# A change to a kernel

A Trainium2 kernel in raw Bass for eight cores. Each change is traced through the code before it is run; then its result is given, and at the end why.

## The inputs

From the reference program:

~~~python
D_MODEL = 1024
BATCH = 8
SEQ = 8192
DEPTH = 4
DEC_BATCH = 32
DEC_SEQ = 64
PAST_LEN = 4096
CHUNK = 64
E_CONV = 1024
G_CONV = 8
E_SGU = 1024
G_SGU = 8
SGU_HEAD = E_SGU // G_SGU
SGU_CHUNK = 128
CONV_W = 3
MIX_WIDTH = E_CONV + E_SGU
IN_COLS = 4 * E_CONV + 3 * E_SGU
EPS = 1e-6
kernel_name = "hymba_shortconv_sgu_streaming_step"
def setup_inputs(seed: int = 0) -> dict:
    key = jax.random.key(seed)
    ks = jax.random.split(key, 16)
    f32 = jnp.float32
    nrm = lambda k, shape, s: jax.random.normal(k, shape, f32) * s
    return {
        "x_prompt": nrm(ks[0], (BATCH, SEQ, D_MODEL), 1.0),
        "x_sample": nrm(ks[1], (DEC_BATCH, DEC_SEQ, D_MODEL), 1.0),
        "state_conv": nrm(ks[2], (DEPTH, DEC_BATCH, CONV_W - 1, E_CONV), 1.0),
        "norm_g": 1.0 + nrm(ks[3], (DEPTH, D_MODEL), 0.02),
        "w_in": nrm(ks[4], (DEPTH, D_MODEL, IN_COLS), D_MODEL ** -0.5),
        "conv_w": nrm(ks[5], (DEPTH, CONV_W, E_CONV), CONV_W ** -0.5),
        "sg_ln_g": 1.0 + nrm(ks[6], (DEPTH, E_SGU), 0.02),
        "sg_ln_b": nrm(ks[7], (DEPTH, E_SGU), 0.02),
        "sg_w": nrm(ks[8], (DEPTH, G_SGU, SGU_CHUNK, SGU_CHUNK), 0.5 * SGU_CHUNK ** -0.5),
        "sg_b": 1.0 + nrm(ks[9], (DEPTH, G_SGU, SGU_CHUNK), 0.1),
        "out_g_conv": 1.0 + nrm(ks[10], (DEPTH, E_CONV), 0.02),
        "out_g_sgu": 1.0 + nrm(ks[11], (DEPTH, E_SGU), 0.02),
        "w_out": nrm(ks[12], (DEPTH, MIX_WIDTH, D_MODEL), 0.5 * MIX_WIDTH ** -0.5),
        "final_g": 1.0 + nrm(ks[13], (D_MODEL,), 0.02),
    }
~~~

## The kernel

This version passes the check below. Parts that the changes do not touch are left out, as marked.

~~~python
import numpy as np
from contextlib import ExitStack
import concourse.bass as bass
import concourse.mybir as mybir
from concourse.bass_utils import run_bass_kernel_spmd
F32 = mybir.dt.float32
BF16 = mybir.dt.bfloat16
F16 = mybir.dt.float16
AF = mybir.ActivationFunctionType
ALU = mybir.AluOpType
D = 1024
DEPTH = 4
EPS = 1e-6
N_CORES = 8
# ... lines 15 to 17 left out
HT = 384
T = 2 * HT
NTB = 6
NSLOT = 8
NPAIR = 28
NOUT = 5
NUNIT = NPAIR + NOUT
# ... lines 25 to 31 stand in the diff
        self.last = {}
        self.dmas = []
    def __call__(self, *parts):
        return [(self, p) for p in parts]
    def note(self, eng, i, is_dma):
        if is_dma:
            self.dmas.append(i)
        else:
            self.last[eng] = i
    def users(self):
        got = set(self.last.values()) | set(self.dmas)
        return got if got else set(self.prev)
class Prog:
    ENGS = ("pe", "act", "dve", "pool", "sp")
# ... lines 46 to 52 left out
    def add(self, eng, fn, reads=(), writes=(), dma=None, ndma=1):
        i = len(self.ops)
        deps = set()
        for r in list(reads) + list(writes):
            if isinstance(r, tuple):
                deps |= r[0].prev
                r[0].note(eng, i, dma is not None)
        for r in reads:
            if r in self.lw:
                deps.add(self.lw[r])
        for w in writes:
            if w in self.lw:
                deps.add(self.lw[w])
            deps.update(self.rd.get(w, ()))
        deps.discard(i)
        for r in reads:
            self.rd.setdefault(r, []).append(i)
        for w in writes:
            self.lw[w] = i
            self.rd[w] = []
        op = dict(id=i, eng=eng, fn=fn, deps=deps, dma=dma, sig=None, need=False,
                  pos=len(self.eng_ops[eng]))
        if dma is not None:
            dma = dma + ("@sw" if eng == "pool" else "@hw")
            op["dma"] = dma
            self.dma_cnt[dma] = self.dma_cnt.get(dma, 0) + ndma
            op["sig"] = (dma, 16 * self.dma_cnt[dma])
        self.ops.append(op)
        self.eng_ops[eng].append(op)
        return i
    def finalize(self):
        for op in self.ops:
            waits = []
            for d in sorted(op["deps"]):
# ... lines 87 to 90 left out
                waits.append(d)
# ... lines 92 to 102 left out
    def emit(self, nc, sems):
        def run(e):
            def body(eng):
                waited = {}
                for op in self.eng_ops[e]:
# ... lines 108 to 114 left out
                    if op["dma"] is not None:
                        for ins in r:
                            ins.then_inc(sems[op["dma"]], 16)
                    elif op["need"]:
                        r.then_inc(sems[("eng", e)], 1)
# ... lines 120 to 129 left out
def build_nc(NT=64, DEPTH=DEPTH):
    nc = bass.Bass("TRN2", target_bir_lowering=False)
    def din(name, shape):
        return nc.dram_tensor(name, list(shape), F32, kind="ExternalInput").ap()
    def dout(name, shape):
        return nc.dram_tensor(name, list(shape), F32, kind="ExternalOutput").ap()
    TS = NSEQ_S * LS
    NBLK = NT + TS // 128
    NTI = NBLK // NTB
# ... lines 139 to 141 left out
    scd = din("sc", [128, DEPTH * 8 * 8])
    wd = din("wu", [DEPTH, NPAIR, 128, 2048])
    wod = din("wo", [DEPTH, 128, 32 * 512])
    cstd = din("cst", [128, C_TOT])
    gnd = din("gn", [2, D])
    sgwd = din("sg_w", [DEPTH, 128, 8, 128])
    sgbd = din("sg_b", [DEPTH, 1024])
    lngd = din("sg_ln_g", [DEPTH, D])
    lnbd = din("sg_ln_b", [DEPTH, D])
    yp = dout("yp", [NT * 128, D])
    ys = dout("ys", [TS, D])
    ncp = dout("ncp", [128, DEPTH * 8 * 2])
    ncs = dout("ncs", [128, DEPTH * 8 * 8])
    nvo = dout("nv", [DEPTH, TS, D])
    wsc = nc.dram_tensor("wsc", [DEPTH, NPAIR, 128, UW], F16, kind="Internal").ap()
    wos = nc.dram_tensor("wos", [DEPTH, 128, 32 * 512], BF16, kind="Internal").ap()
    xsc = nc.dram_tensor("xsc", [NBLK * 128, D], F32, kind="Internal").ap()
    xnsc = nc.dram_tensor("xnsc", [NBLK * 128, D], F16, kind="Internal").ap()
    cur = [(nc.sbuf_base + 63) // 64 * 64]
    def sb(name, shape, dtype, at=None):
        nbytes = int(np.prod(shape[1:])) * (4 if dtype == F32 else 2)
        off = cur[0] if at is None else at
        if at is None:
# ... lines 165 to 180 stand in the diff
    sq_at = cur[0]
    SQ = sb("sq", [128, NSQ, 2, T], BF16)
    SQH = sb("sqh", [128, NSQ, 2 * T], F16, at=sq_at)
# ... lines 184 to 190 stand in the diff
    GN = sb("gnb", [128, 1024], F32)
    BNST = sb("bnst", [128, NTB, 2, 6], F32)
    MV = sb("mv", [128, NTB, 4], F32)
    RS = sb("rs", [128, 2, 8], F32)
    MH = sb("mh", [128, 8], F32)
    SS = sb("ss", [128, 8], F32)
    FT = sb("ft", [128, NF, 2 * FW], F32)
    assert cur[0] <= nc.sbuf_top, (cur[0], nc.sbuf_top)
    nc.alloc_sbuf_tensor("arena", [128, (cur[0] - nc.sbuf_base + 3) // 4], F32)
    PS = nc.alloc_psum_tensor("bank", [128, 8, 512], F32)[:]
    P = Prog()
    f_free = [(i, frozenset()) for i in range(NF)]
    def falloc():
        i, prev = f_free.pop(0)
        return Buf(i, FT[:, i, :], prev)
    def ffree(b):
        f_free.append((b.idx, frozenset(b.users())))
    def pv(b, off=0, n=T):
        return b.ap.rearrange("p (c t) -> p c t", c=2)[:, :, off:off + n]
    def rsqrt(ap, n, res):
        P.add("pool", lambda eng: eng.tensor_scalar(out=ap, in0=ap, scalar1=EPS, scalar2=None, op0=ALU.add),
              reads=[res], writes=[res])
        P.add("pool", lambda eng: eng.tensor_tensor(out=ap, in0=ap, in1=MH[:, 0:n], op=ALU.pow),
              reads=[res, "mh"], writes=[res])
    def cc(col):
        return CST[:, col:col + 1]
    steps = [(l, t) for l in range(DEPTH) for t in range(NTI)]
    NS = len(steps)
# ... lines 219 to 221 left out
    def out_chunks(u):
        c0 = (u - NPAIR) * 7
# ... lines 224 to 231 left out
    def emit_wload(n):
# ... lines 233 to 242 left out
        c0, nch = out_chunks(u)
# ... lines 244 to 249 left out
    def first_unit(n):
        u, sl = n, n % NSLOT
        if u < NPAIR:
            combos(WR[:, sl, :], wres(sl))
            P.add("sp", lambda eng: [eng.dma_start(out=wsc[0, u], in_=WR[:, sl, :])], reads=wres(sl),
                  writes=[f"wsc0_{u}"], dma=f"wst{sl}")
        else:
            c0, nch = out_chunks(u)
            P.add("sp", lambda eng: [eng.dma_start(out=wos[0, :, c0 * 512:(c0 + nch) * 512], in_=WRB[:, sl, 0:nch * 512])],
                  reads=wres(sl), writes=[f"wos0_{u}"], dma=f"wst{sl}")
    def raw_upto(n):
        while raw_next[0] < min(n, NUNIT):
# ... lines 262 to 266 left out
    prep = dict(layer=None, todo=[], pend=[], n=0)
    def prep_begin(l):
        prep.update(layer=l, todo=list(range(NPAIR)), pend=[])
    def prep_gain():
        l = prep["layer"]
        if l is None or not prep["pend"] or prep["pend"][0][2]:
# ... lines 273 to 287 stand in the diff
        if l is None:
            return
        if prep["pend"]:
            u, k, _ = prep["pend"].pop(0)
            res = [f"st{k}_{p}" for p in range(7)]
            combos(ST[:, k, :], res)
            P.add("sp", lambda eng, u=u, k=k: [eng.dma_start(out=wsc[l, u], in_=ST[:, k, :])], reads=res,
                  writes=[f"wsc{l}_{u}"], dma=f"stst{k}")
    def prep_fetch():
        l = prep["layer"]
        if l is not None and prep["todo"] and len(prep["pend"]) < NST:
            u = prep["todo"].pop(0)
            k = prep["n"] % NST
            prep["n"] += 1
# ... lines 302 to 310 stand in the diff
        c0, nch = out_chunks(u)
        P.add("pool", lambda eng: [eng.dma_start(out=wos[l, :, c0 * 512:(c0 + nch) * 512], in_=wod[l, :, c0 * 512:(c0 + nch) * 512])],
              writes=[f"wos{l}_{u}"], dma=f"wo{u}")
    def layer_loads(l):
        par = l % 2
        P.add("pool", lambda eng: [eng.dma_start(out=WMT[:, par, :, :], in_=sgwd[l])], writes=[f"wmt{par}"], dma=f"wmtl{par}")
    def bias_load(l):
        P.add("pool", lambda eng: [eng.dma_start(out=GBP, in_=sgbd[l:l + 1, :].broadcast_to([128, 1024]))],
              writes=["gbp"], dma="gbpl")
    def layer_prep(l):
        par = l % 2
        P.add("dve", lambda eng: eng.memset(WMT[64:128, par, :, 0:64], 0.0), reads=[f"wmt{par}"], writes=[f"wmt{par}"])
        for h in range(2):
            b = 6 + h
            P.add("pe", lambda eng, b=b, h=h: eng.matmul(
                PS[:, b, :], ONE1, WMT[:, par, h * 4:(h + 1) * 4, :], start=True, stop=True),
                reads=[f"wmt{par}", "one"], writes=[f"ps{b}"])
            for gi in range(4):
                g = h * 4 + gi
                P.add("dve", lambda eng, b=b, g=g, gi=gi: eng.scalar_tensor_tensor(
                    out=GBP[:, g * 128:(g + 1) * 128], in0=PS[:, b, gi * 128:(gi + 1) * 128],
                    scalar=cc(C_LNB + l * 8 + g), in1=GBP[:, g * 128:(g + 1) * 128], op0=ALU.mult, op1=ALU.add),
                    reads=[f"ps{b}", "cst", "gbp"], writes=[f"gbp"])
    def sample_loads(l):
        P.add("pool", lambda eng: [
            eng.dma_start(out=WMS[0:64, :, 0:64], in_=sgwd[l, 0:64, :, 0:64]),
            eng.dma_start(out=WMS[64:128, :, 64:128], in_=sgwd[l, 0:64, :, 0:64])],
            writes=["wms"], dma="wmsl", ndma=2)
    def gain_load(l, eng="pool"):
        P.add(eng, lambda eng: [eng.dma_start(out=GN, in_=gnd[l:l + 1, :].broadcast_to([128, 1024]))],
              writes=["gn"], dma="gnl")
    def src_rows(gb):
        return xp[gb * 128:(gb + 1) * 128, :] if gb < NT else xs[(gb - NT) * 128:(gb - NT + 1) * 128, :]
    def dst_rows(gb):
        return yp[gb * 128:(gb + 1) * 128, :] if gb < NT else ys[(gb - NT) * 128:(gb - NT + 1) * 128, :]
    def x_load(l, gb, eng="sp"):
        b = falloc()
        src = src_rows(gb) if l == 0 else xsc[gb * 128:(gb + 1) * 128, :]
        P.add(eng, lambda eng: [eng.dma_start(out=b.ap[:, 0:1024], in_=src)], reads=[f"xd{gb}"] if l else [],
              writes=b(0), dma=f"fl{b.idx}{eng}")
# ... lines 351 to 359 stand in the diff
        xap = b.ap[:, 0:1024]
        tap, tres = xt(k)
        P.add("act", lambda eng: eng.activation(out=tap, in_=xap, func=AF.Square, scale=1.0 / 32.0,
                                                accum_out=SS[:, si:si + 1]),
              reads=b(0), writes=tres + [f"ss{si}"])
        rsqrt(SS[:, si:si + 1], 1, f"ss{si}")
        return si
    def rms_gain(b, k, si, last=False):
        xap = b.ap[:, 0:1024]
        tap, tres = xt(k)
        out = xap if last else tap
# ... lines 371 to 385 stand in the diff
            P.add("sp", lambda eng, hf=hf: [eng.dma_start_transpose(
                out=XN[:, 2 * hf:2 * hf + 2, :, :].rearrange("p a k t -> p (a k) t"),
                in_=xnsc[r0 + hf * HT:r0 + (hf + 1) * HT, :])],
                reads=[f"xnd{t * NTB + hf * 3 + i}" for i in range(3)], writes=[f"xn{2 * hf}", f"xn{2 * hf + 1}"], dma=f"xnl{hf}")
    def xn_combos():
        for o, a, b, op in ((4, 2, 3, ALU.add), (2, 0, 2, ALU.subtract), (5, 4, 0, ALU.subtract), (6, 1, 5, ALU.subtract)):
            P.add("dve", lambda eng, o=o, a=a, b=b, op=op: eng.tensor_tensor(
                out=XN[:, o, :, :], in0=XN[:, a, :, :], in1=XN[:, b, :, :], op=op),
                reads=[f"xn{a}", f"xn{b}"], writes=[f"xn{o}"])
# ... lines 395 to 398 left out
    def product(it, p, bank, start):
        xo, wp = OPERAND[p]
        if it.kind == "v":
            i, sls = it.i, it.slots
            def mm(eng):
                ins = None
                for k in range(4):
                    ins = eng.matmul(PS[:, bank, :], XN[:, xo, k, i * 128:(i + 1) * 128], WR[:, sls[k], wp * 512:(wp + 1) * 512],
# ... lines 407 to 409 left out
        else:
            sl = it.slot
            def mm(eng):
                ins = None
                for k in range(4):
                    ins = eng.matmul(PS[:, bank, 0:HT], WR[:, sl, wp * 512 + k * 128:wp * 512 + (k + 1) * 128], XN[:, xo, k, :],
# ... lines 416 to 427 left out
        it.x, it.y, it.z = 3 * k, 3 * k + 1, 3 * k + 2
        it.n = 512 if it.kind == "v" else HT
        it.s = falloc()
# ... lines 431 to 454 left out
    def rest(it):
# ... lines 456 to 459 left out
        if it.kind == "v":
            it.d1, it.d2 = falloc(), falloc()
            out1 = it.d1.ap[:, 0:1024].rearrange("p (c t) -> p c t", c=2)
            it.out2, res1, it.res2 = it.d2.ap[:, 512:1024], it.d1(0), it.d2(1)
        else:
            it.d = falloc()
# ... lines 466 to 468 left out
        yz, y = PS[:, it.y:it.y + 2, 0:n], it.y
        s12 = it.s.ap[:, 0:2 * n].rearrange("p (c t) -> p c t", c=2)
        P.add("dve", lambda eng: eng.tensor_tensor(out=out1, in0=yz, in1=s12, op=ALU.add),
              reads=[f"ps{y}", f"ps{y + 1}"] + it.s(0, 1), writes=res1)
    carry = []
    def do_step(s):
        l, t = steps[s]
        par = l % 2
        ubase = s * NUNIT
# ... lines 478 to 484 stand in the diff
            if s == 0:
                raw_upto(u)
        items = []
        for i in range(3):
            it = Item()
            it.kind, it.i, it.slots = "v", i, [slot(k) for k in range(4)]
            it.release = [ubase + k for k in range(4)] if i == 2 else []
            it.need = 4
            items.append(it)
        for m in range(4):
            for q in range(4):
# ... lines 496 to 499 left out
                items.append(it)
# ... lines 501 to 507 left out
        def ln(it, which):
            b = it.d1 if which == 0 else it.d2
            tb = it.i + 3 * which
            gb = gb0 + tb
            rr = b(0) if which == 0 else b(0, 1)
            mvr = f"mv{tb}"
            for half in range(2):
                P.add("dve", lambda eng, half=half: eng.bn_stats(BNST[:, tb, half, :], b.ap[:, half * 512:(half + 1) * 512]),
                      reads=rr, writes=[f"bnst{tb}_{half}"])
            P.add("dve", lambda eng: eng.bn_aggr(MV[:, tb, 0:2], BNST[:, tb, :, :]),
                  reads=[f"bnst{tb}_0", f"bnst{tb}_1"], writes=[mvr])
            rsqrt(MV[:, tb, 1:2], 1, mvr)
            P.add("pool", lambda eng: eng.tensor_scalar(
                out=MV[:, tb, 2:3], in0=MV[:, tb, 0:1], scalar1=MV[:, tb, 1:2], scalar2=-1.0, op0=ALU.mult, op1=ALU.mult),
                reads=[mvr], writes=[mvr])
        def ln_apply(it, which):
            b = it.d1 if which == 0 else it.d2
            tb = it.i + 3 * which
            gb = gb0 + tb
            rr = b(0) if which == 0 else b(0, 1)
            mvr = f"mv{tb}"
            P.add("act", lambda eng: eng.activation(
                out=VN[:, tb, :], in_=b.ap[:, 0:1024], func=AF.Identity, scale=MV[:, tb, 1:2], bias=MV[:, tb, 2:3]),
                reads=rr + [mvr], writes=[f"vn{tb}"])
            if gb >= NT:
                P.add("act", lambda eng: eng.activation(
                    out=b.ap[:, 0:1024], in_=b.ap[:, 0:1024], func=AF.Identity, scale=MV[:, tb, 1:2], bias=MV[:, tb, 2:3]),
# ... lines 535 to 542 stand in the diff
        A = {}
        def a_gate_in(m):
            h, c = A[m]["h"], A[m]["c"]
            if mixed:
                ch = falloc()
                hv = pv(h)
                cv = pv(c)
                o = pv(ch, 0, FW)
                P.add("dve", lambda eng: eng.tensor_tensor(out=o[:, :, 2:514], in0=cv[:, :, 0:512], in1=hv[:, :, 0:512], op=ALU.mult),
                      reads=h(0, 1, 2, 3) + c(0, 1, 2, 3), writes=ch(0))
                for i in range(2):
                    P.add("dve", lambda eng, i=i: eng.tensor_tensor(
                        out=o[:, i, 514:778].rearrange("p (s c) -> p s c", s=NSEQ_S)[:, :, 2:66],
                        in0=cv[:, i, 512:768].rearrange("p (s c) -> p s c", s=NSEQ_S),
                        in1=hv[:, i, 512:768].rearrange("p (s c) -> p s c", s=NSEQ_S), op=ALU.mult),
                        reads=h(0, 1, 2, 3) + c(0, 1, 2, 3), writes=ch(1 + i))
                P.add("pool", lambda eng: eng.tensor_copy(o[:, :, 0:2], PST[:, l, 2 * m:2 * m + 2, :]), reads=[f"pst{l}_{m}"], writes=ch(3))
                for i in range(2):
                    c0 = (l * 8 + 2 * m + i) * 8
                    P.add("pool", lambda eng, i=i, c0=c0: eng.tensor_copy(
                        o[:, i, 514:778].rearrange("p (s c) -> p s c", s=NSEQ_S)[:, :, 0:2],
                        SST[:, c0:c0 + 8].rearrange("p (s r) -> p s r", s=NSEQ_S)), reads=["sst"], writes=ch(4 + i))
# ... lines 565 to 587 left out
        def a_tap(m, i):
            if i == 0:
                A[m]["acc"] = falloc()
            acc, ch = A[m]["acc"], A[m]["ch"]
# ... lines 592 to 597 left out
        def a_conv(m, i):
            acc, ch = A[m]["acc"], A[m]["ch"]
# ... lines 600 to 609 left out
        def gate(x, y):
            P.add("dve", lambda eng: eng.tensor_tensor(out=pv(y), in0=pv(x), in1=pv(y), op=ALU.mult),
                  reads=x(0, 1, 2, 3) + y(0, 1, 2, 3), writes=y(0, 1, 2, 3))
            ffree(x)
# ... lines 614 to 616 left out
        def square(y, k, i):
            P.add("act", lambda eng: eng.activation(out=SQ[:, k, i, :], in_=pv(y)[:, i, :], func=AF.Square),
                  reads=y(2 * i, 2 * i + 1), writes=[f"sq{k}_{i}"])
        def ycat(y, z, j, col):
            for i in (1, 0):
                P.add("dve", lambda eng, i=i: eng.scalar_tensor_tensor(
                    out=YC[:, j + i, :], in0=pv(y)[:, i, :], scalar=cc(col + i), in1=pv(z)[:, i, :], op0=ALU.mult, op1=ALU.mult),
                    reads=y(0, 1, 2, 3) + z(0, 1, 2, 3) + ["cst"], writes=[f"yc{j + i}"])
            ffree(y)
            ffree(z)
        def sq_add(m, base):
            k = [(base + i) % 4 for i in range(4)]
            for a, b in {1: ((0, 1),), 3: ((2, 3), (0, 2))}.get(m, ()):
                a, b = k[a], k[b]
                P.add("dve", lambda eng, a=a, b=b: eng.tensor_tensor(out=SQ[:, a, :, :], in0=SQ[:, a, :, :], in1=SQ[:, b, :, :], op=ALU.add),
                      reads=[f"sq{x}_{i}" for x in (a, b) for i in range(2)], writes=[f"sq{a}_0", f"sq{a}_1"])
            if m == 3:
# ... lines 634 to 648 stand in the diff
        def mix_mm(g):
            for hf, tbs in ((0, (0, 1, 2, 3)), (1, (4, 5))):
                def mm(eng, hf=hf, tbs=tbs):
                    ins = None
                    for tb in tbs:
                        wm = WMS[:, g, :] if gb0 + tb >= NT else WMT[:, par, g, :]
                        ins = eng.matmul(PS[:, 6 + hf, (tb % 4) * 128:(tb % 4 + 1) * 128], VN[:, tb, g * 128:(g + 1) * 128], wm,
                                         start=True, stop=True)
                    return ins
                P.add("pe", mm, reads=[f"vn{tb}" for tb in tbs] + [f"wmt{par}"] + (["wms"] if mixed else []),
                      writes=[f"ps{6 + hf}"])
        def mix_out(m, i):
            g = 2 * m + i
            if i == 0:
                B[m]["m"] = falloc()
# ... lines 664 to 666 left out
            def stt(out, in0, in1, rb):
                P.add("dve", lambda eng: eng.scalar_tensor_tensor(
                    out=out, in0=in0, scalar=cc(C_LNG + l * 8 + g), in1=in1, op0=ALU.mult, op1=ALU.add),
                    reads=rb + ["gbp", "cst"], writes=mb(2 * i, 2 * i + 1))
            bank = PS[:, 6:8, :].rearrange("p a c -> p (a c)")
            if not mixed:
                stt(o.rearrange("p (b t) -> p b t", b=6), bank[:, 0:768].rearrange("p (b t) -> p b t", b=6),
                    gp.unsqueeze(1).broadcast_to([128, 6, 128]), ["ps6", "ps7"])
            else:
                stt(o[:, 0:512].rearrange("p (b t) -> p b t", b=4), bank[:, 0:512].rearrange("p (b t) -> p b t", b=4),
                    gp.unsqueeze(1).broadcast_to([128, 4, 128]), ["ps6"])
                stt(o[:, 512:768].rearrange("p (b t) -> p b t", b=4), bank[:, 512:768].rearrange("p (b t) -> p b t", b=4),
# ... lines 679 to 720 stand in the diff
                if it.i == 2:
                    apply_next(0)
                elif it.i == 1 and carry:
                    carry.pop(0)()
            elif it.kind == "a":
                if m == 0 and it.q < 2:
                    apply_next(2 + 2 * it.q)
                elif it.q == 0:
                    silu(A[m - 1]["z"], 1)
                elif it.q == 1:
                    square(A[m - 1]["acc"], m - 1, 0)
                elif it.q == 3:
                    a_tap(m, 0)
            elif it.q == 0:
                silu(A[3]["z"] if m == 0 else B[m - 1]["z"], 1)
            elif m == 0:
# ... lines 737 to 739 left out
        def act_second(it):
            m = it.m
            if it.kind == "v":
                if it.i == 2:
                    apply_next(1)
                elif it.i == 0 and carry:
                    carry.pop(0)()
            elif it.kind == "a":
                if m == 0 and it.q < 2:
                    apply_next(3 + 2 * it.q)
                elif it.q == 0:
                    silu(A[m - 1]["z"], 0)
# ... lines 752 to 758 stand in the diff
                silu(A[3]["z"] if m == 0 else B[m - 1]["z"], 0)
            elif m == 0:
                square(A[3]["acc"], 3, 1)
            else:
                square(B[m - 1]["m"], m, 1)
        def vec_early(it):
# ... lines 765 to 767 left out
            elif it.kind == "a" and it.q == 0:
# ... lines 769 to 773 left out
            elif it.kind == "b" and it.q == 0:
# ... lines 775 to 777 left out
                    gate(A[3]["b"], A[3]["acc"])
                else:
                    B[m] = {}
                    gate(B[m - 1]["u"], B[m - 1]["m"])
        def vec(it):
            m = it.m
# ... lines 784 to 825 stand in the diff
                    ycat(B[m - 1]["m"], B[m - 1]["z"], 8 + 2 * (m - 1), C_OGB + l * 8 + 2 * (m - 1))
        for it in items:
            if it.kind == "v":
                it.m = None
        prev = None
        for it in items:
            need(min(it.need + 2, NPAIR))
# ... lines 833 to 835 left out
            if prev is not None:
                last_sum(prev)
            vec_early(it)
            act_first(it)
            if prev is not None:
                last_product(prev)
            if it.kind == "a" and it.m == 0 and it.q == 0 and t == 0:
# ... lines 843 to 850 stand in the diff
            act_second(it)
            if it.kind == "a":
                A.setdefault(it.m, {})
            vec(it)
            rest(it)
            if it.kind == "a":
                A[it.m]["hcbz"[it.q]] = it.d
            elif it.kind == "b":
# ... lines 859 to 861 left out
        if t == 0 and l + 1 < DEPTH:
            prep_begin(l + 1)
        X = {}
        obank = [6, 7] + [3 - prev.x + i for i in range(3)] + [prev.x + i for i in range(3)]
        on = [0]
        blocks = [(h, 3 * g + i) for g in range(2) for h in range(2) for i in range(3)]
        obk = {}
        def o_mm(i, part):
            h, tb = blocks[i]
            bank = obank[on[0] % 8]
            on[0] += 1
            obk[(i, part)] = bank
            cs = [h * 16 + part * 8 + kk for kk in range(8)]
            def mm(eng):
                ins = None
                for kk, c in enumerate(cs):
                    sl = slot(NPAIR + c // 7)
                    ins = eng.matmul(PS[:, bank, :], YC[:, part * 8 + kk, tb * 128:(tb + 1) * 128],
                                     WRB[:, sl, (c % 7) * 512:(c % 7 + 1) * 512], start=(kk == 0), stop=(kk == 7))
                return ins
            P.add("pe", mm, reads=[f"yc{part * 8 + kk}" for kk in range(8)] +
                  sorted({f"w{slot(NPAIR + c // 7)}_{c % 7}" for c in cs}), writes=[f"ps{bank}"])
        def evac(i, part):
            h, tb = blocks[i]
            bank = obk[(i, part)]
            b = X[tb]
            xh = b.ap[:, h * 512:(h + 1) * 512]
            P.add("dve", lambda eng: eng.scalar_tensor_tensor(
                out=xh, in0=PS[:, bank, :], scalar=RS[:, part, tb:tb + 1], in1=xh, op0=ALU.mult, op1=ALU.add),
                reads=[f"ps{bank}", f"rs{part}"] + b(0), writes=b(0))
# ... lines 892 to 923 stand in the diff
            jobs.append((i, 1))
            if i + LEAD < 12:
                jobs.append((i + LEAD, 0))
        last_use = {}
        for jn, (i, part) in enumerate(jobs):
            for kk in range(8):
                last_use[NPAIR + (blocks[i][0] * 16 + part * 8 + kk) // 7] = jn
        for tb in range(4):
            X[tb] = x_load(l, gb0 + tb)
        for jn, (i, part) in enumerate(jobs):
            o_mm(i, part)
            for u in range(NPAIR, NUNIT):
                if last_use[u] == jn:
                    release_unit(ubase + u)
            if jn == 0:
# ... lines 939 to 945 left out
                    square(B[3]["m"], 0, k)
                ycat(B[3]["m"], B[3]["z"], 14, C_OGB + l * 8 + 6)
                sq_add(2, 1)
                sq_add(3, 1)
                for tb in range(4, NTB):
# ... lines 951 to 978 stand in the diff
            while carry:
                carry.pop(0)()
        if l + 1 < DEPTH:
            if t < NOUT:
                per = 1 if NTI >= NOUT else NOUT
                for u in range(t * per, min(NOUT, (t + 1) * per)):
                    cast_out(l + 1, NPAIR + u)
            if t == NTI - 2:
                layer_loads(l + 1)
            if mixed:
                assert not prep["todo"] and not prep["pend"]
# ... lines 990 to 993 left out
    def pre_out(tb):
        b, k, si = xb[tb]
        rms_gain(b, k, si)
        xn_store(k, tb)
        ffree(b)
    P.add("pool", lambda eng: eng.memset(ONES, 1.0 / 1024.0), writes=["ones"])
    P.add("pool", lambda eng: eng.memset(MH, -0.5), writes=["mh"])
    P.add("pool", lambda eng: eng.memset(ONE1, 1.0), writes=["one"])
    xb = [x_load(0, tb) for tb in range(2)]
    gain_load(0, "sp")
    xb += [x_load(0, tb) for tb in range(2, NTB + 2)]
# ... lines 1005 to 1019 stand in the diff
    bias_load(0)
    P.add("sp", lambda eng: [eng.dma_start(out=SST, in_=scd)], writes=["sst"], dma="scl")
    xn_combos()
    for s in range(NS):
        do_step(s)
    P.add("sp", lambda eng: [eng.dma_start(out=ncp, in_=PST.rearrange("p l j r -> p (l j r)"))],
          reads=[f"pst{l}_{m}" for l in range(DEPTH) for m in range(4)], dma="ncpst")
    P.add("sp", lambda eng: [eng.dma_start(out=ncs, in_=SNEW.rearrange("p l j r -> p (l j r)"))],
          reads=[f"snew{l}_{m}_{i}" for l in range(DEPTH) for m in range(4) for i in range(2)], dma="ncsst")
    P.finalize()
    with ExitStack() as es:
        sems = {}
        for i, s in enumerate(P.sem_names()):
# ... lines 1033 to 1040 left out
def make_in_maps(inputs, NT=64, n_cores=N_CORES):
    g = {k: np.asarray(v, dtype=np.float32) for k, v in inputs.items()}
    win, wout = g["w_in"], g["w_out"]
    depth = win.shape[0]
    wu = np.empty((depth, NPAIR, 128, 4, 512), np.float32)
    wk = win.reshape(depth, 2, 4, 128, 7168)
    QUART = ((0, 0), (1, 0), (1, 1), (0, 1))
    for k in range(4):
        for p, (kh, ch) in enumerate(QUART):
            wu[:, k, :, p, :] = wk[:, kh, k, :, 5120 + ch * 512:5632 + ch * 512]
    def pair(u, c0):
        for p, (kh, ch) in enumerate(QUART):
            blk = wk[:, kh, :, :, c0 + ch * 128:c0 + (ch + 1) * 128]
            wu[:, u, :, p, :] = blk.transpose(0, 2, 1, 3).reshape(depth, 128, 512)
    for m in range(4):
        for q, o in enumerate((0, 2048, 1024, 3072)):
            pair(4 + 4 * m + q, o + m * 256)
        for q, o in enumerate((4096, 6144)):
            pair(20 + 2 * m + q, o + m * 256)
    wo = wout.reshape(depth, 16, 128, 2, 512).transpose(0, 2, 3, 1, 4).reshape(depth, 128, 32 * 512)
    def chan(a):
# ... lines 1062 to 1068 stand in the diff
                  sg_w=np.ascontiguousarray(g["sg_w"].transpose(0, 3, 1, 2)),
                  sg_b=np.ascontiguousarray(g["sg_b"].reshape(depth, 1024)),
                  sg_ln_g=np.ascontiguousarray(g["sg_ln_g"]), sg_ln_b=np.ascontiguousarray(g["sg_ln_b"]))
    maps = []
    for c in range(n_cores):
        m = dict(shared)
        m["xp"] = np.ascontiguousarray(g["x_prompt"][c, :NT * 128])
        m["xs"] = np.ascontiguousarray(g["x_sample"][NSEQ_S * c:NSEQ_S * (c + 1)].reshape(NSEQ_S * LS, D))
        sc = g["state_conv"][:, NSEQ_S * c:NSEQ_S * (c + 1)].reshape(depth, NSEQ_S, 2, 8, 128)
        m["sc"] = np.ascontiguousarray(sc.transpose(4, 0, 3, 1, 2).reshape(128, depth * 64))
        maps.append(m)
    return maps
def unpack(r, depth=DEPTH):
    yp = r["yp"]
    ys = r["ys"].reshape(NSEQ_S, LS, D)
    ncp = r["ncp"].reshape(128, depth, 8, 2).transpose(1, 3, 2, 0).reshape(depth, 2, D)
    ncs = r["ncs"].reshape(128, depth, 8, NSEQ_S, 2).transpose(1, 3, 4, 2, 0).reshape(depth, NSEQ_S, 2, D)
    nv = r["nv"].reshape(depth, NSEQ_S, LS, D)
    return yp, ys, ncp, ncs, nv
def kernel(x_prompt, x_sample, state_conv, norm_g, w_in, conv_w, sg_ln_g, sg_ln_b,
# ... lines 1089 to 1094 left out
    res = run_bass_kernel_spmd(nc, in_maps, core_ids=list(range(N_CORES)))
# ... lines 1096 to 1109 left out
~~~

## The check

Each version is built for the chip and then run in the instruction-level simulator with its race detector on. The run must end, and the outputs must be finite and agree with the reference within bounds. A version can fail by a data race, a semaphore race, a deadlock, NaN or inf, wrong values, a read of memory that it has not written, or a refusal by the build. The simulator fills memory that was never written with NaN and refuses most reads of bytes that still belong to an earlier tile.

## Change 1, to the kernel above

~~~diff
--- before.py
+++ after.py
@@ -25,7 +25,7 @@
 UW = 3584
 C_CW, C_OGA, C_OGB, C_LNG, C_LNB = 0, 96, 128, 160, 192
 C_GAIN = 224
-C_TOT = 224 + 16 * DEPTH
+C_TOT = 224 + 16 * (DEPTH - 1)
 class Buf:
     def __init__(self, idx, ap, prev):
         self.idx, self.ap, self.prev = idx, ap, prev
@@ -165,16 +165,16 @@
             cur[0] += (nbytes + 63) // 64 * 64
         return nc.alloc_sbuf_tensor_at(name, list(shape), dtype, offset=off)[:]
     NF = 8
-    FW = 784
+    FW = 778
     NSQ = 4
-    NST = 1
+    NST = 2
     ONES = sb("ones", [128, 8], BF16)
     ONE1 = sb("one", [128, 128], BF16)
     CST = sb("cst", [128, C_TOT], F32)
     PST = sb("pst", [128, DEPTH, 8, 2], F32)
     SST = sb("sst", [128, DEPTH * 8 * 8], F32)
     SNEW = sb("snew", [128, DEPTH, 8, 8], F32)
-    XT = sb("xtok", [128, 2, 1024], F16)
+    XT = sb("xtok", [128, 1024], F16)
     XN = sb("xn", [128, 7, 4, HT], F16)
     VN = sb("vn", [128, NTB, 1024], BF16)
     YC = sb("ycat", [128, 16, T], BF16)
@@ -184,7 +184,9 @@
     wr_at = cur[0]
     WR = sb("wring", [128, NSLOT, UW], F16)
     WRB = sb("wringb", [128, NSLOT, UW], BF16, at=wr_at)
+    st_at = cur[0]
     ST = sb("stage", [128, NST, UW], F16)
+    LNR = sb("lnrow", [128, NST, UW // 2], F32, at=st_at)
     WMT = sb("wmt", [128, 2, 8, 128], BF16)
     WMS = sb("wms", [128, 8, 128], BF16)
     GBP = sb("gbp", [128, 1024], F32)
@@ -273,15 +275,17 @@
             return
         u, k, _ = prep["pend"][0]
         prep["pend"][0] = (u, k, True)
-        c0 = C_GAIN + 16 * l
-        if u < 4:
-            io = ST[:, k, 0:2048].rearrange("p (a c) -> p a c", a=4)
-            gv = CST[:, c0:c0 + 16].rearrange("p (a k) -> p a k", a=4)[:, :, u:u + 1].broadcast_to([128, 4, 512])
-        else:
-            io = ST[:, k, 0:2048].rearrange("p (a c) -> p a c", a=16)
-            gv = CST[:, c0:c0 + 16].unsqueeze(2).broadcast_to([128, 16, 128])
-        res = [f"st{k}_{p}" for p in range(4)]
-        P.add("pool", lambda eng: eng.tensor_tensor(out=io, in0=io, in1=gv, op=ALU.mult), reads=res + ["cst"], writes=res)
+        c0 = C_GAIN + 16 * (l - 1)
+        for kh, (p0, p1) in enumerate(((0, 3), (1, 2))):
+            quad = ST[:, k, 0:2048].rearrange("p (a c) -> p a c", a=4)[:, p0:p1 + 1:p1 - p0, :]
+            for kk in range(4):
+                if u < 4 and kk != u:
+                    continue
+                io = quad if u < 4 else quad[:, :, kk * 128:(kk + 1) * 128]
+                col = c0 + p0 * 4 + kk
+                res = [f"st{k}_{p0}", f"st{k}_{p1}"]
+                P.add("act", lambda eng, io=io, col=col: eng.activation(out=io, in_=io, func=AF.Copy, scale=cc(col)),
+                      reads=res + ["cst"], writes=res)
     def prep_tick():
         prep_gain()
         l = prep["layer"]
@@ -302,9 +306,8 @@
             P.add("pool", lambda eng, u=u, k=k: [eng.dma_start(out=ST[:, k, 0:2048], in_=wd[l, u])],
                   writes=[f"st{k}_{p}" for p in range(7)], dma=f"stl{k}")
             prep["pend"].append((u, k, False))
-    def ticks():
-        prep_tick()
-        for _ in range(-(-(NPAIR + 1) // (3 * (NTI - 1))) - 1):
+    def prep_flush():
+        while prep["layer"] is not None and (prep["todo"] or prep["pend"]):
             prep_fetch()
             prep_tick()
     def cast_out(l, u):
@@ -351,9 +354,9 @@
         return b
     ss_n = [0]
     def xt(k):
-        if k < 2:
-            return XT[:, k, :], [f"xt{k}"]
-        return SQH[:, k - 2, 0:1024], [f"sq{k - 2}_0", f"sq{k - 2}_1"]
+        if k < 0:
+            return XT, ["xt"]
+        return SQH[:, k, 0:1024], [f"sq{k}_0", f"sq{k}_1"]
     def rms_sum(b, k):
         si = ss_n[0] % 8
         ss_n[0] += 1
@@ -371,15 +374,19 @@
         P.add("dve", lambda eng: eng.scalar_tensor_tensor(out=out, in0=xap, scalar=SS[:, si:si + 1], in1=GN,
                                                           op0=ALU.mult, op1=ALU.mult),
               reads=b(0) + [f"ss{si}", "gn"], writes=b(0) if last else tres)
-    def rms_scale(b, k, si):
+    def rms_scale(b, k, si, eng):
         xap = b.ap[:, 0:1024]
         tap, tres = xt(k)
-        P.add("pool", lambda eng: eng.tensor_scalar(out=tap, in0=xap, scalar1=SS[:, si:si + 1], scalar2=None, op0=ALU.mult),
-              reads=b(0) + [f"ss{si}"], writes=tres)
+        if eng == "act":
+            P.add("act", lambda eng: eng.activation(out=tap, in_=xap, func=AF.Copy, scale=SS[:, si:si + 1]),
+                  reads=b(0) + [f"ss{si}"], writes=tres)
+        else:
+            P.add("dve", lambda eng: eng.tensor_scalar(out=tap, in0=xap, scalar1=SS[:, si:si + 1], scalar2=None, op0=ALU.mult),
+                  reads=b(0) + [f"ss{si}"], writes=tres)
     def xn_store(k, gb):
         tap, tres = xt(k)
         P.add("sp", lambda eng: [eng.dma_start(out=xnsc[gb * 128:(gb + 1) * 128, :], in_=tap)],
-              reads=tres, writes=[f"xnd{gb}"], dma=f"xnst{k}")
+              reads=tres, writes=[f"xnd{gb}"], dma=f"xnst{k + 1}")
     def xn_load(t):
         r0 = t * T
         for hf in range(2):
@@ -478,7 +485,6 @@
         last_layer = l == DEPTH - 1
         mixed = t == NTI - 1
         gb0 = t * NTB
-        pre = l == 0 and t + 1 < NTI
         def slot(u):
             return (ubase + u) % NSLOT
         def need(u):
@@ -535,8 +541,8 @@
                     reads=rr + [mvr], writes=rr)
                 for gx, op in ((gbuf[0], ALU.mult), (gbuf[1], ALU.add)):
                     P.add("pool", lambda eng, gx=gx, op=op: eng.tensor_tensor(
-                        out=b.ap[:, 0:1024], in0=b.ap[:, 0:1024], in1=gx.ap[:, 0:1024], op=op),
-                        reads=rr + gx(0), writes=rr)
+                        out=b.ap[:, 0:1024], in0=b.ap[:, 0:1024], in1=gx[0], op=op),
+                        reads=rr + gx[1], writes=rr)
                 P.add("sp", lambda eng: [eng.dma_start(out=nvo[l, (gb - NT) * 128:(gb - NT + 1) * 128, :], in_=b.ap[:, 0:1024])],
                       reads=rr, dma=f"fs{b.idx}")
             ffree(b)
@@ -634,15 +640,16 @@
                 a = k[0]
                 P.add("dve", lambda eng: eng.tensor_tensor(out=SQ[:, a, 0, :], in0=SQ[:, a, 0, :], in1=SQ[:, a, 1, :], op=ALU.add),
                       reads=[f"sq{a}_0", f"sq{a}_1"], writes=[f"sq{a}_0"])
-        def rstd(part, bank, base):
+        def rstd(part, bank, base, col=0):
             def mm(eng):
                 ins = None
                 for tb in range(NTB):
-                    ins = eng.matmul(PS[:, bank, tb:tb + 1], SQ[:, base, 0, tb * 128:(tb + 1) * 128], ONES[:, 0:1],
+                    ins = eng.matmul(PS[:, bank, col + tb:col + tb + 1], SQ[:, base, 0, tb * 128:(tb + 1) * 128], ONES[:, 0:1],
                                      start=True, stop=True)
                 return ins
             P.add("pe", mm, reads=[f"sq{base}_0", "ones"], writes=[f"ps{bank}"])
-            P.add("dve", lambda eng: eng.tensor_copy(RS[:, part, 0:NTB], PS[:, bank, 0:NTB]),
+        def rstd_out(part, bank, col=0):
+            P.add("dve", lambda eng: eng.tensor_copy(RS[:, part, 0:NTB], PS[:, bank, col:col + NTB]),
                   reads=[f"ps{bank}"], writes=[f"rs{part}"])
             rsqrt(RS[:, part, 0:NTB], NTB, f"rs{part}")
         B = {}
@@ -679,42 +686,32 @@
                     gp[:, 0:64].unsqueeze(1).broadcast_to([128, 4, 64]), ["ps7"])
         gbuf = []
         if mixed:
+            prep_flush()
             for src in (lngd, lnbd):
-                b = falloc()
-                P.add("pool", lambda eng, b=b, src=src: [eng.dma_start(out=b.ap[:, 0:1024], in_=src[l:l + 1, :].broadcast_to([128, 1024]))],
-                      writes=b(0), dma=f"fl{b.idx}p")
-                gbuf.append(b)
+                k = len(gbuf)
+                P.add("pool", lambda eng, k=k, src=src: [eng.dma_start(out=LNR[:, k, 0:1024], in_=src[l:l + 1, :].broadcast_to([128, 1024]))],
+                      writes=[f"st{k}_{p}" for p in range(7)], dma=f"stl{k}")
+                gbuf.append((LNR[:, k, 0:1024], [f"st{k}_{p}" for p in range(7)]))
         xpre = {}
+        def pre_at(k):
+            return (gb0 + NTB + k, -1) if k >= 3 else (gb0 + 2 * NTB + k, k + 1)
+        def pre_ok(k):
+            return l == 0 and t + (1 if k >= 3 else 2) < NTI
         def pre_load(k):
-            if pre:
-                xpre[k] = x_load(0, gb0 + NTB + k)
+            if pre_ok(k):
+                xpre[k] = x_load(0, pre_at(k)[0])
         def pre_sum(k):
-            if pre:
-                xpre[k] = (xpre[k], rms_sum(xpre[k], k % 2))
+            if pre_ok(k):
+                xpre[k] = (xpre[k], rms_sum(xpre[k], pre_at(k)[1]))
         def pre_out(k):
-            if pre:
+            if pre_ok(k):
                 b, si = xpre[k]
-                rms_gain(b, k % 2, si)
-                xn_store(k % 2, gb0 + NTB + k)
-                ffree(b)
-        def late_load():
-            if l == 0 and t + 2 < NTI:
-                for k in range(2):
-                    xpre[6 + k] = x_load(0, gb0 + 2 * NTB + k)
-        def late_sum(k):
-            if l == 0 and t + 2 < NTI:
-                xpre[6 + k] = (xpre[6 + k], rms_sum(xpre[6 + k], k))
-        def late_out(k):
-            if l == 0 and t + 2 < NTI:
-                b, si = xpre[6 + k]
-                rms_gain(b, k, si)
-                xn_store(k, gb0 + 2 * NTB + k)
+                gb, xk = pre_at(k)
+                rms_gain(b, xk, si)
+                xn_store(xk, gb)
                 ffree(b)
         def apply_next(n):
             ln_apply(items[n // 2], n % 2)
-            if n == 5:
-                for b in gbuf:
-                    ffree(b)
         def act_first(it):
             m = it.m
             if it.kind == "v":
@@ -752,7 +749,8 @@
                 elif it.q == 1:
                     square(A[m - 1]["acc"], m - 1, 1)
                 elif it.q == 2:
-                    pre_sum(2 + m)
+                    if m > 0:
+                        pre_sum(2 + m)
                 else:
                     a_tap(m, 1)
             elif it.q == 0:
@@ -784,42 +782,42 @@
             if it.kind == "v":
                 if it.i > 0:
                     ln(items[it.i - 1], 1)
-                if it.i == 0:
-                    prep_fetch()
-                elif it.i == 1:
-                    while carry:
+                for _ in range(1 if it.i == 0 else len(carry)):
+                    if carry:
                         carry.pop(0)()
-                else:
-                    prep_gain()
             elif it.kind == "a":
                 if it.q == 0:
                     if m == 0:
                         ln(items[2], 1)
                 elif it.q == 1:
-                    pre_load(2 + m)
                     if m == 0:
-                        ticks()
+                        prep_tick()
                     if m > 0:
                         ycat(A[m - 1]["acc"], A[m - 1]["z"], 2 * (m - 1), C_OGA + l * 8 + 2 * (m - 1))
                 elif it.q == 2:
                     if m > 0:
                         sq_add(m - 1, 0)
                     a_gate_in(m)
+                    if m < 3:
+                        pre_load(3 + m)
                 else:
                     a_conv(m, 0)
-                    pre_out(2 + m)
+                    if m == 0:
+                        prep_fetch()
+                    else:
+                        pre_out(2 + m)
             elif it.q == 0:
                 mix_out(m, 0)
-                if m == 2:
+                if m == 1:
                     prep_fetch()
-                elif m == 3:
-                    prep_gain()
                 if m == 1:
                     sq_add(3, 0)
                 elif m > 1:
                     sq_add(m - 2, 1)
             else:
                 mix_out(m, 1)
+                if m == 1:
+                    rstd_out(0, 7, 256)
                 if m == 0:
                     ycat(A[3]["acc"], A[3]["z"], 6, C_OGA + l * 8 + 6)
                 else:
@@ -843,8 +841,8 @@
                 layer_prep(l)
             if it.kind == "b":
                 mix_mm(2 * it.m + it.q)
-                if it.m == 2 and it.q == 0:
-                    rstd(0, it.y, 0)
+                if it.m == 1 and it.q == 1:
+                    rstd(0, 7, 0, 256)
             sixth(it)
             if prev is not None:
                 last_grab(prev)
@@ -892,32 +890,32 @@
             if part == 0 or h == 0:
                 return
             gb = gb0 + tb
-            k = tb + 2 if tb < 4 else tb - 4
-            def final():
-                si = hold.pop(0)
-                rms_gain(b, k, si, last=True)
-                P.add("sp", lambda eng: [eng.dma_start(out=dst_rows(gb), in_=b.ap[:, 0:1024])], reads=b(0), dma=f"fs{b.idx}")
-                ffree(b)
-            def norm():
+            k = tb % 4
+            si = []
+            def total():
+                si.append(rms_sum(b, k))
+            def scale(eng):
                 if last_layer:
-                    hold.append(rms_sum(b, k))
-                    if later:
-                        later.pop(0)()
-                    later.append(final)
-                    return
-                rms_scale(b, k, rms_sum(b, k))
-                xn_store(k, gb)
+                    rms_gain(b, k, si[0], last=True)
+                    P.add("sp", lambda eng: [eng.dma_start(out=dst_rows(gb), in_=b.ap[:, 0:1024])], reads=b(0), dma=f"fs{b.idx}")
+                else:
+                    rms_scale(b, k, si[0], eng)
+                    xn_store(k, gb)
                 ffree(b)
             if not last_layer:
-                P.add("sp", lambda eng: [eng.dma_start(out=xsc[gb * 128:(gb + 1) * 128, :], in_=b.ap[:, 0:1024])],
-                      reads=b(0), writes=[f"xd{gb}"], dma=f"fs{b.idx}")
+                P.add("act", lambda eng: [eng.dma_start(out=xsc[gb * 128:(gb + 1) * 128, :], in_=b.ap[:, 0:1024])],
+                      reads=b(0), writes=[f"xd{gb}"], dma=f"fa{b.idx}")
             if tb < NTB - 2:
-                norm()
+                total()
+                if later:
+                    later.pop(0)("act")
+                later.append(scale)
             else:
-                carry.append(norm)
-                if last_layer and tb == NTB - 1:
-                    carry.append(lambda: later.pop(0)())
-        hold, later = [], []
+                if later:
+                    later.pop(0)("act")
+                carry.append(total)
+                carry.append(lambda: scale("dve"))
+        later = []
         LEAD = 4
         jobs = [(i, 0) for i in range(LEAD)]
         for i in range(12):
@@ -951,28 +949,37 @@
                     X[tb] = x_load(l, gb0 + tb)
                 if s + 1 < NS:
                     xn_load(steps[s + 1][1])
-                late_load()
+                for k in range(2):
+                    pre_load(k)
             if jn == LEAD - 1:
                 for k in range(LEAD - 1):
                     evac(k, 0)
-                rstd(1, obank[on[0] % 8], 1)
+            elif jn == LEAD:
+                bank = obank[on[0] % 8]
                 on[0] += 1
+                rstd(1, bank, 1)
                 evac(LEAD - 1, 0)
-            elif jn >= LEAD:
+                rstd_out(1, bank)
+            if jn >= LEAD:
                 evac(i, part)
             if part == 1:
-                if i in (1, 9):
-                    ticks()
-                elif i == 4:
+                if i in (0, 3, 8):
+                    prep_gain()
+                if i in (1, 4):
+                    prep_tick()
+                if i in (2, 5):
                     prep_fetch()
-                elif i == 8:
-                    prep_gain()
-                if i in (3, 4):
-                    late_sum(i - 3)
-                if i in (5, 6):
-                    late_out(i - 5)
-                if i == 6 and s + 1 < NS:
-                    xn_combos()
+                if i in (2, 3, 9):
+                    pre_sum({2: 0, 3: 1, 9: 2}[i])
+                if i in (3, 4, 10):
+                    pre_out({3: 0, 4: 1, 10: 2}[i])
+                if i == 5:
+                    pre_load(2)
+                if i == 6:
+                    while later:
+                        later.pop(0)("act")
+                    if s + 1 < NS:
+                        xn_combos()
                 if i == 1 and mixed and l + 1 < DEPTH:
                     bias_load(l + 1)
         if s + 1 == NS:
@@ -1005,15 +1012,17 @@
     P.add("sp", lambda eng: [eng.dma_start(out=CST, in_=cstd)], writes=["cst"], dma="cload")
     for n in range(NSLOT):
         emit_wload(n)
-    for tb in range(NTB + 2):
-        k = (2, 3, 4, 5, 0, 1, 2, 3)[tb]
+    for tb in range(NTB + 3):
+        k = (0, 1, 2, 3, -1, 0, 1, 2, 3)[tb]
         si = rms_sum(xb[tb], k)
         xb[tb] = (xb[tb], k, si)
         if tb > 0:
             pre_out(tb - 1)
+        if tb == 1:
+            xb.append(x_load(0, NTB + 2))
         if tb == NTB:
             xn_load(0)
-    pre_out(NTB + 1)
+    pre_out(NTB + 2)
     P.add("dve", lambda eng: eng.memset(WMS, 0.0), writes=["wms"])
     P.add("dve", lambda eng: eng.memset(PST, 0.0), writes=[f"pst{l}_{m}" for l in range(DEPTH) for m in range(4)])
     layer_loads(0)
@@ -1062,7 +1071,7 @@
         return a.reshape(-1, 128).T
     cst = np.concatenate([chan(g[k]) for k in ("conv_w", "out_g_conv", "out_g_sgu", "sg_ln_g", "sg_ln_b")], axis=1)
     gain = g["norm_g"].reshape(depth, 2, 4, 128)
-    gain = np.stack([gain[:, kh] for kh, ch in QUART], axis=1).transpose(3, 0, 1, 2).reshape(128, depth * 16)
+    gain = np.stack([gain[:, kh] for kh, ch in QUART], axis=1).transpose(3, 0, 1, 2).reshape(128, depth * 16)[:, 16:]
     cst = np.ascontiguousarray(np.concatenate([cst, gain], axis=1))
     shared = dict(wu=np.ascontiguousarray(wu.reshape(depth, NPAIR, 128, 2048)), wo=np.ascontiguousarray(wo), cst=cst,
                   gn=np.stack([g["norm_g"][0], g["final_g"]]),
~~~

### Trace

1. Inventory, in diff order.
- `C_TOT` loses 16 columns.
- `FW` goes 784 to 778 and `NST` 1 to 2. `XT` becomes one row, and `LNR` aliases `ST` as F32.
- `prep_gain` moves from one pool op to ACT Copy ops with `scale=cc(col)`.
- `ticks` goes and `prep_flush` comes.
- `xt(k)` is remapped: k<0 is XT, 0..3 is SQH. `rms_scale` takes an engine, and `xn_store` names are `xnst{k+1}`.
- `pre` and the late functions become `pre_at`/`pre_ok`.
- LN rows use `LNR` instead of two F buffers.
- `rstd` is split, with a column offset; part 0 goes to bank 7 columns 256..261.
- The vec schedule, the evac tail (`total`, `scale`, `later`, `carry`), ACT-issued xsc stores (`fa`), the output-phase hooks, the prologue and the host gain slice change.

2. Space, in bytes per partition: ones 64, one 256, cst 272*4=1088, pst 256, sst 1024, snew 1024, xtok 2048, xn 21504, vn 12288, ycat 24576, sq 12288. That is 76416. Adding wring 57344, stage 2*7168=14336, wmt 4096, wms 2048, gbp 4096 and gn 4096 gives 162432. Adding bnst 320, mv 128, rs 64, mh 64 and ss 64 gives 163072. FT is 8*1556*4=49792, total 212864. The Trainium skill gives about 208 KiB usable, 212992. It fits by 128 bytes if the base is near zero; the base value is not printed.

3. Does FW=778 hold every access? The widest is `o[:, i, 514:778]`, ending exactly at 778. The 264 columns are 4*66, matching `s=NSEQ_S`. X rows use 0:1024 of 1556. It holds.

4. Gain columns. The host layout is 16*l + 4*p + k with layer 0 cut by `[:, 16:]`, 48 columns left, and `c0 = C_GAIN + 16 * (l - 1)`. For l=3, p0=1, kk=3 the column is 224+32+7=263, below 272. QUART gives kh 0 to p 0 and 3, and kh 1 to p 1 and 2. The slices 0:4:3 and 1:3:1 pick those. For u<4 the contraction chunk is u, so one column scales all 512. For pairs, each 128 columns belong to chunk kk. Prep never runs for l=0. Values agree.

5. Is the ACT op legal? ACT takes a [128,1] fp32 scale pointer per the skill, with fp16 SBUF in and out and an identical in-place pattern. `AF.Copy` with a pointer scale is new among the printed lines; the builder's treatment is not shown.

6. Stage slots. `prep_fetch` needs `len(pend) < 2` and uses k = n%2. With one entry pending at (n-1)%2, the new load takes the other slot. `prep_gain` marks only pend[0] and `prep_tick` pops the same entry, so gain always precedes `combos`. Up to three ticks per step over ten steps finish 28 units; `while prep["layer"] is not None and (prep["todo"] or prep["pend"])` would finish any rest before LNR is loaded. Each trip fetches then pops, so it ends, and the assert holds.

7. LNR row k covers 1792*4=7168 bytes, exactly ST row k. The load writes all seven `st{k}_*` names, so it follows the stores, and the pool readers carry the same names. The next layer's pool DMA into ST then depends on pool reads. Whether finalize keeps a same-engine dependency for a DMA rests on left-out lines 87 to 90.

8. Does the rstd of part 0 damage the mix results? At b m=1 q=1, `mix_mm(3)` writes bank 7 columns 0..255, then `rstd(0, 7, 0, 256)` writes 256..261. `start=True` clears bits over the bank, but not data, and the mix groups are already complete single matmuls. `mix_out(1, 1)` and `rstd_out(0, 7, 256)` both read `ps7`, before the next `mix_mm` is added, which waits for both. SQ[0] was folded at m=1 q=0 by `sq_add(3, 0)`, and is next overwritten by B[3]'s square. Sound.

9. The rstd of part 1 is at jn=4, job (0,1). The first consumer of `rs1` is evac(0,1), added after `rstd_out(1, bank)`. Its bank is obank[5], not yet used by an output job. SQ[1] must survive from `sq_add(3, 1)` at jn 0: the first output-phase SQ writer is `pre_sum(0)` at i=2 (slot 1), later than jn 4. Survives.

10. Are deferred sums harmed by shared scratch? `rms_sum` leaves only junk in tap; the lasting value is SS. Scale and store are emitted together, so a junk write never lands between them unordered, since `tres` names both halves. SS cycles through 8, with only a few outstanding.

11. Output phase buffers: X0..X5 plus pre 0 and 1 make 8, as the old late load did.
- i=3: `pre_out(0)` frees one.
- i=4: X0 and pre 1 are freed.
- i=5: X1 is freed, then `pre_load(2)` allocates, leaving five held.
- i=6: X2 is freed.
- i=10: X3 and pre 2 are freed.
X4 and X5 go to carry.

12. Carry order is total4, scale4, total5, scale5. Next step: act_second i=0 pops total4, vec i=0 scale4, act_first i=1 total5, vec i=1 scale5. X5 lives slightly longer than before, but mixed steps no longer hold two gbuf buffers, so the old mixed peak bounds this. In the last step the closing `while carry` pops all four, and `later` was emptied at i=10.

13. A phase, layer 0: pre 3 is loaded at m=0 q2, summed at m=1 q2, out at m=1 q3. At q3 the live set is about ch, acc, b, s and two pre buffers, six or seven, below 8; some frees stand in left-out lines. Pre 5 goes out at m=3, before `xn_load` of t+1 at jn=0.

14. Row coverage: prologue rows 0..8 include t=1's first three; step t supplies k 3..5 of t+1 and k 0..2 of t+2. At t=NTI-2 only the t+1 part runs. In the prologue, `xb.append` at tb=1 follows `pre_out(0)`, so a buffer is free among the eight. `xn_load(0)` follows row 5's store.

15. ACT stores into xsc use per-buffer `fa` semaphores; `b.users()` collects DMAs, so reuse waits for completion. `xd{gb}` orders the next layer's load. Each semaphore has one transfer in flight.

16. Weighing. Every dependency points to an earlier-added op, so no cycle forms. Remaining risks are the 128-byte space margin, the Copy pointer scale and the hidden same-engine filter; none is shown to fail. The riskiest new access is LNR over ST, closed by `writes=[f"st{k}_{p}" for p in range(7)]` after `prep_flush()`. The forecast is a pass.

Verdict before the run: it passes the check (chance of passing: 82 in 100).

### Result

The version was refused by the build.

~~~text
AssertionError: SBUF tensor ft_68 [179584, 229376) overlaps the runtime-reserved last 8 bytes [229368, 229376) of each SBUF partition; it must end at or below offset 229368
  line 1102, in kernel: nc = _get_nc(64)
  line 1048, in _get_nc: _NC_CACHE[NT] = build_nc(NT)
  line 199, in build_nc: FT = sb("ft", [128, NF, 2 * FW], F32)
  line 166, in sb: return nc.alloc_sbuf_tensor_at(name, list(shape), dtype, offset=off)[:]
~~~

## Trying a fix

The message puts `ft_68` at [179584, 229376), while the last 8 bytes, from 229368, are reserved. `FT` takes 8*1556*4 = 49792 bytes, and step 2's 163072 bytes before it put the first tile at 16512, which step 2 left open. The change adds 7168 bytes with `NST = 2`; the single `XT` row returns 2048, `C_TOT` 64 and `FW = 778` 384. The end thus moves by 4672, from 224704 to 229376, so `NST = 2` set it off. The repair must free at least 8 bytes without dropping the second stage slot or cutting `FW`, which `o[:, i, 514:778]` fills. `MH` and `SS` hold 32 bytes each but occupy 64 each by rounding. One 64-byte tile holds both and moves `FT` down 64. No other printed tile passes the limit.

~~~diff
--- before.py
+++ after.py
@@ -195,6 +195,7 @@
     MV = sb("mv", [128, NTB, 4], F32)
     RS = sb("rs", [128, 2, 8], F32)
-    MH = sb("mh", [128, 8], F32)
-    SS = sb("ss", [128, 8], F32)
+    MHSS = sb("mhss", [128, 16], F32)
+    MH = MHSS[:, 0:8]
+    SS = MHSS[:, 8:16]
     FT = sb("ft", [128, NF, 2 * FW], F32)
     assert cur[0] <= nc.sbuf_top, (cur[0], nc.sbuf_top)
~~~

`FT` becomes [179520, 229312), 56 bytes below the limit. `MH` and `SS` keep disjoint bytes, their shapes and their names `mh` and `ss{si}`, so no dependency changes. The sliced views are indexed again, as other printed views are. The remaining risk lies in what the refusal hid: the `AF.Copy` with a pointer scale, the count of live buffers in left-out lines, and the same-engine filter for the loads into `ST`. None is shown to fail. Chance of passing: 84 in 100.

The patched version passed the check.

The run confirms that the tile `MHSS` brings `FT` below the limit, and that the Copy scaling, the buffer count and the loads into `ST` pass the check; the patched version was not run on a chip. The patch cures the fault. It gives up no overlap, no order and no part of the change. Packing `BNST` and `MV` into one tile would also free 64 bytes.

## Why change 1 failed

The rule that decides the case is in the message: an SBUF tensor must end below the last 8 bytes of the partition, which the runtime reserves. The 224 KiB partition and its 16 KiB scratch are in the Trainium skill's page "SBUF — State Buffer". Before the change, 4664 bytes stood free under the limit, so neither the start of the first tile nor the reserved tail mattered.

On a chip. The build refuses this version, so no program exists and nothing reaches a chip.

The trace in hindsight. Step 2 went wrong. Its sum of 212864 is right, but it says "It fits by 128 bytes if the base is near zero". The figure 212992 already has the 16 KiB scratch taken off, so the condition should have been a base near 16384. The step then took the remaining 128 bytes as free.

The printed line `cur = [(nc.sbuf_base + 63) // 64 * 64]` rounds the start up. With the 8 reserved bytes, the largest start that fits is 16448, which is only 64 above 16384. The base and the reserved tail are not printed before the run, but so thin a margin after a growth of 4672 should have weighed much more in the forecast.

Step 16 lists the "128-byte space margin" as a risk, then says that none is shown to fail and puts a pass at 82. The other two risks that it lists, the Copy pointer scale and the hidden same-engine filter, did not fail the check in the patched version.

To carry over. When a change alters the sizes of SBUF tensors, compute the end address as base plus padded sizes against the partition's last usable byte. Treat a margin of a couple of hundred bytes as unsettled until the base and any reserved tail are known.
